# A change to a kernel

A Trainium2 kernel in raw Bass. Each change is traced through the code before it is run; then its result is given, and at the end why.

## The inputs

From the reference program:

~~~python
D_MODEL = 1024
BATCH = 1
SEQ = 512
DEPTH = 2
HEAD_DIM = 64
RET_HEADS = 8
DIL_HEADS = 8
SB_HEADS = D_MODEL // HEAD_DIM
RET_WIDTH = RET_HEADS * HEAD_DIM
DIL_WIDTH = DIL_HEADS * HEAD_DIM
SB_WIDTH = SB_HEADS * HEAD_DIM
HYB_IN = 4 * RET_WIDTH + 3 * DIL_WIDTH
D_FF = 2816
BLOCK = 128
RET_CHUNK = 128
RET_ROPE_THETA = 10000.0
ROPE_THETA = 500000.0
ROPE_DIM = HEAD_DIM // 4
DILATED_PATTERNS = ((128, 1), (512, 4), (2048, 16))
NORM_EPS = 1e-6
GN_EPS = 1e-5
N_EVEN = (DEPTH + 1) // 2
N_ODD = DEPTH // 2
MIX_WIDTH = D_MODEL
POOL_WIDTH = D_MODEL // 2
POOL_WINDOWS = (2, 4, 8, 16)
POOL_GROUPS = len(POOL_WINDOWS)
POOL_GC = POOL_WIDTH // POOL_GROUPS
NSA_HEADS = (MIX_WIDTH - POOL_WIDTH) // HEAD_DIM
KV_GROUPS = 2
HEADS_PER_GROUP = NSA_HEADS // KV_GROUPS
N_BRANCH = 3
CMP_LEN = 32
CMP_STRIDE = 16
SEL_LEN = 64
SEL_TOPN = 16
WINDOW = 512
Q_BLOCK = 128
D_FF_2 = 4 * D_MODEL
ROPE_THETA_2 = 10000.0
EPS = 1e-6
NEG = -1e30
FORCED_SCORE = 1e4
def setup_inputs(seed=0):
    out = dict(first_inputs(seed))
    for name, value in second_inputs(seed + 1).items():
        if name != "x":
            out[name + "_2"] = value
    return out
def setup_inputs(seed=0):
    import zlib
    import numpy as np
    out = dict(_drawn_inputs(seed))
    spreads = {}
    factors = {'ffn1_norm': 3.903,
     'ffn2_norm': 5.185,
     'ret_gn': 6.666,
     'final_norm': 2.67,
     'b_mod_2': 2.736,
     'norm1_2': 6.794,
     'q_norm_2': 8.0,
     'k_norm_2': 8.0}
    for name, (base, spread) in spreads.items():
        noise = np.random.default_rng([zlib.crc32(name.encode()), seed]).standard_normal(out[name].shape)
        drawn = base * np.exp(spread * noise) if base else spread * noise
        out[name] = __import__('jax').numpy.asarray(drawn.astype(out[name].dtype))
    for name, factor in factors.items():
        out[name] = (out[name] * factor).astype(out[name].dtype)
    return out
~~~

## The kernel

This version passes the check below. Parts that the changes do not touch are left out, as marked.

~~~python
import numpy as np
import concourse.bass as bass
from concourse import mybir
from contextlib import ExitStack
ALIGN = 32
F32, F32R = mybir.dt.float32, mybir.dt.float32r
ALU = mybir.AluOpType
ACT = mybir.ActivationFunctionType
AX = mybir.AxisListType
T = 512
KT = 8
RING = 4
AHEAD = 3
# ... lines 14 to 16 left out
F1_0, HYB, F2_0, F1_1, STICK, F2_1, NSA_0, REL_0, NSA_1, REL_1 = range(10)
# ... lines 18 to 22 left out
    def up(self, key, by=1):
        self.count += by
        if not self.counted:
            assert key not in self.at, key
            self.at[key] = self.count
        assert self.at[key] == self.count
        return self.sem, by
# ... lines 30 to 34 left out
    def then_inc(self, sem, by):
        return self
# ... lines 37 to 39 left out
    def wait_ge(self, sem, value):
        if self.passed.get(sem, 0) < value:
            self.passed[sem] = value
            if self.eng is not None:
                self.eng.wait_ge(sem, value)
    def table(self, name):
        if self.table_set != name and self.eng is not None:
            self.eng.preload_act_table_set(name)
        self.table_set = name
# ... lines 49 to 52 left out
    def activation(self, o, a, f, **kw):
        return self.eng.activation(o, a, f, **kw) if self.eng is not None else Blank()
    def tensor_tensor(self, o, a, b, f):
        return self.eng.tensor_tensor(o, a, b, f) if self.eng is not None else Blank()
    def scalar_tensor_tensor(self, o, a, s, b, f, g):
        return self.eng.scalar_tensor_tensor(o, a, s, b, f, g) if self.eng is not None else Blank()
    def tensor_scalar(self, o, a, s, t, f, g=None):
        if self.eng is None:
            return Blank()
        return self.eng.tensor_scalar(o, a, s, t, f) if g is None else self.eng.tensor_scalar(o, a, s, t, f, g)
# ... lines 63 to 70 left out
    def tensor_tensor_scan(self, *a):
        return self.eng.tensor_tensor_scan(*a) if self.eng is not None else Blank()
    def tensor_copy(self, o, a):
        return self.eng.tensor_copy(o, a) if self.eng is not None else Blank()
    def memset(self, o, v):
        return self.eng.memset(o, v) if self.eng is not None else Blank()
# ... lines 77 to 83 left out
    def add(self, ap, size, pooled=False):
        self.src.append((ap, size))
        if pooled:
            self.pooled.add(len(self.src) - 1)
        return len(self.src) - 1
def plan_ffn(stream, win, wout):
    steps, folds = [], [(c, k) for c in range(6) for k in range(9)]
    def fold(n):
        for _ in range(n):
# ... lines 93 to 123 left out
    before = gate_up(0, None)
    before = gate_up(1, before)
    down(0, before)
    before = gate_up(2, None)
# ... lines 128 to 135 left out
    def unit():
        at[0] += 1
        return stream.add(w[at[0] - 1], 1024)
    steps = []
# ... lines 140 to 169 left out
    def out(half, d):
        k = (4, 0)[half] * 128
        return ("out", half, d, stream.add(wo[d, :, k:k + 512], 512))
# ... lines 173 to 181 left out
def plan_stick(stream, w, wo):
    at = [0]
    def unit():
        at[0] += 1
        return stream.add(w[at[0] - 1], 1024, True)
    steps = []
# ... lines 188 to 191 left out
    for j in range(4):
        steps.append(("v", 1, j, unit()))
        if j == 0:
            steps.append(("v evac", 0))
# ... lines 196 to 245 stand in the diff
    return steps
def plan_nsa(stream, w, wo):
    at = [0]
    def unit():
        at[0] += 1
        return stream.add(w[at[0] - 1], 1024)
    def out(d, k, n):
        return ("out", d, k, n, stream.add(wo[d, :, k * 128:(k + n) * 128], n * 128))
    steps = [("kv", j, unit()) for j in range(4)]
# ... lines 255 to 302 left out
    steps = []
    def up(p, before):
        t0 = 0
        if p == 0:
            units = [stream.add(w1[t], 1024) for t in range(4)]
            steps.append(("first", units))
            steps.extend([("evac", 0, 0), ("evac", 0, 1), ("evac", 0, 2)])
            t0, before = 4, (0, 3)
        for t in range(t0, 8):
            steps.append(("up", p, t, stream.add(w1[8 * p + t], 1024)))
            if before:
                steps.append(("evac",) + before)
            before = (p, t)
        return before
# ... lines 317 to 325 left out
    before = up(0, None)
    before = up(1, before)
    down(0, before)
    before = up(2, None)
    down(1, before)
    before = up(3, None)
# ... lines 332 to 334 left out
def two_block_kernel(nc, ins, out):
    with ExitStack() as ctx:
# ... lines 337 to 352 left out
        ps = ctx.enter_context(nc.psum_tensor("ps", [128, 8, T], F32))
# ... lines 354 to 360 left out
        rstd = sb("rstd", [128, T])
# ... lines 362 to 367 left out
        one = sb("one", [128, 2])
# ... lines 369 to 380 left out
        tmp = sb("tmp", [128, slots, T], offset=slots_at)
# ... lines 382 to 384 left out
        def B(b):
            return ps[:, b, :]
        def S(i):
            return tmp[:, i, :]
        def Sr(i):
            return tmpr[:, i, :]
        def region(main, small_):
            return main.rearrange("p s c -> p (s c)"), small_
        def block_of(reg, hd, j):
            if j == 2:
                return reg[1][:, 256 * hd:256 * hd + 256]
            c = 1024 * hd + (0, 512, None, 896)[j]
            return reg[0][:, c:c + T - 128 * j]
        PSCOL = (0, 0, 0, 384)
        stream = Stream()
        steps = {
            F1_0: plan_ffn(stream, ins["f1i"][0], ins["f1o"][0]),
            HYB: plan_hyb(stream, ins["hyb"], ins["hybo"]),
            F2_0: plan_ffn(stream, ins["f2i"][0], ins["f2o"][0]),
            F1_1: plan_ffn(stream, ins["f1i"][1], ins["f1o"][1]),
            STICK: plan_stick(stream, ins["sb"], ins["sbo"]),
# ... lines 406 to 413 left out
        def signal(name):
            every.append(Signal(ctx.enter_context(nc.semaphore(name))))
            return every[-1]
# ... lines 417 to 425 left out
        unit = signal("pe_unit")
# ... lines 427 to 431 left out
        rstd_up, rstd_t_up = signal("dve_rstd"), signal("dve_rstd_t")
        a_hi, a_lo = signal("act_a_hi"), signal("dve_a_lo")
# ... lines 434 to 441 left out
        score, low, ex, den, soft = (signal("pe_score"), signal("dve_low"), signal("act_ex"), signal("dve_den"),
                                     signal("dve_soft"))
        soft_pool = signal("pool_soft")
        turn, tee_a, tee_v, val = signal("pe_turn"), signal("act_tee"), signal("dve_tee"), signal("pe_val")
        rz, r_val, r_sq, r_var, r_rs, r_y, r_fin = (signal("dve_rz"), signal("pe_rval"), signal("act_r_sq"),
                                                    signal("pe_r_var"), signal("act_r_rs"), signal("dve_r_y"),
                                                    signal("dve_r_fin"))
# ... lines 449 to 456 stand in the diff
        n_sq, n_var, n_rs, n_new, n_nrm, n_sn, n_rot = (signal("act_n_sq"), signal("dve_n_var"), signal("act_n_rs"),
                                                        signal("dve_n_new"), signal("dve_n_nrm"), signal("dve_n_sn"),
# ... lines 459 to 472 left out
        def lo_of(u):
            return w_lo_pool[u] if u in stream.pooled else w_lo[u]
# ... lines 475 to 481 stand in the diff
               STICK: region(tmp[:, 45:49, :], S(49)),
               NSA_0: region(tmp[:, 24:28, :], S(28))}
        TEE[NSA_1] = TEE[NSA_0]
        DIL_BIAS, NSA_BIAS = S(47), S(35)
        DEC = (S(48), S(49))
        GROUPS = ((3,), (2, 0), (1,))
        def q_slots(i):
            return 33 + 4 * (i % 2), 32 + 4 * (i % 2)
        def k_slots(i):
# ... lines 491 to 533 left out
        def last_add(s, d, half=1):
            p = {F1_0: 2, HYB: 1, F2_0: 2, F1_1: 2, STICK: 1, F2_1: 2, NSA_0: 6, REL_0: 3, NSA_1: 6}[s - 1]
            return (s - 1, p, d) if half or finish_halves(s, d) == WHOLE else (s - 1, p, d, "half")
        unit_at, bank_of = {}, {}
        def look_up():
            for s in steps:
                n = -1
                for step in steps[s]:
                    kind = step[0]
                    if kind == "first":
                        for m, u in enumerate(step[1:] if s in FFN else step[1]):
                            n += 1
                            bank_of[u] = n
                            unit_at[s, ("gate", "up")[m] if s in FFN else "up", 0, 0 if s in FFN else m] = u
                    elif kind in ("gate", "up", "down") and len(step) == 4:
                        n += 1
                        bank_of[step[3]] = n % (6 if s in FFN else 8)
                        unit_at[(s,) + step[:3]] = step[3]
                    elif kind == "gate":
                        bank_of[step[2]] = step[1] % 2
                        unit_at[s, "gate", step[1]] = step[2]
                    elif kind == "v":
                        unit_at[s, "v", step[1]] = step[3]
# ... lines 557 to 564 stand in the diff
                        unit_at[(s,) + step[:2]] = step[2]
                    elif kind == "out" and s in (HYB, STICK):
                        n += 1
                        _, half, d, u = step
                        unit_at[s, "out", half, d] = u
# ... lines 570 to 586 stand in the diff
            return small[:, n, 0:16] if what == "kv" else small[:, 9 + n, 0:2]
        def pe_program(pe):
            free = {b: [] for b in range(8)}
            def claim(b):
                for sig, key in free[b]:
                    pe.wait_ge(*sig[key])
                free[b] = []
            def h_of(s):
                return lambda k: (hh[:, k, :], hl[:, k, :], h_hi, (s, k), h_lo, (s, k))
# ... lines 596 to 598 left out
            def product(b, u, mov, ks, start, stop, at=0):
                c = u % RING
                for n, k in enumerate(ks):
                    mh, ml, sig_h, key_h, sig_l, key_l = mov(k)
                    w = slice((k - at) * 128, (k - at + 1) * 128)
                    pe.wait_ge(*w_hi[u])
                    pe.wait_ge(*sig_h[key_h])
                    pe.matmul(B(b), wh[:, c, w], mh, start=start and n == 0, stop=False)
                    pe.wait_ge(*lo_of(u))
                    pe.matmul(B(b), wl[:, c, w], mh, start=False, stop=False)
                    pe.wait_ge(*sig_l[key_l])
                    m = pe.matmul(B(b), wh[:, c, w], ml, start=False, stop=stop and n == len(ks) - 1)
                return m
# ... lines 612 to 649 left out
            def triangle_turn(s, i, z, hd, kts, b, sig, c0=0):
                for kt in kts:
                    c = c0 + PSCOL[kt]
                    for t in range(kt, 4):
                        src = block_of(z, hd, 3 - t)[:, kt * 128:(kt + 1) * 128]
                        m = pe.transpose(ps[:, b, c + (t - kt) * 128:c + (t - kt + 1) * 128], src, ident[:, :])
                return m
            def values(o, tees, v, start, stop):
                for kt in range(4):
                    for hd in range(2):
                        m = pe.matmul(ps[64 * hd:64 * hd + 64, o, kt * 128:T], v(kt, hd), block_of(tees, hd, kt),
                                      start=start and kt == 0, stop=stop and kt == 3)
                return m
# ... lines 663 to 704 left out
            def hyb(s):
                for step in steps[s]:
# ... lines 707 to 721 left out
                    elif kind == "score":
# ... lines 723 to 738 left out
                        else:
                            for g, js in enumerate(((0,), (1, 3), (2,))):
                                bs = ((2, 3), (4, 5), (2, 3))[g]
# ... lines 742 to 750 left out
                    elif kind == "turn":
# ... lines 752 to 763 left out
                        triangle_turn(s, i, Z[s][0], 1, (2,), 0, turn, 256).then_inc(*turn.up((s, i, 4)))
                        free[0] = [(tee_a, (s, i, 4))]
                    elif kind == "val":
                        i = step[1]
                        pe.wait_ge(*tee_a[s, i, 4])
                        pe.wait_ge(*v_up[s, 0, 3])
                        claim(6)
                        values(6, TEE[s], lambda kt, hd: vd[:, kt, (2 * i + hd) * 64:(2 * i + hd) * 64 + 64],
                               True, True).then_inc(*val.up((s, i)))
# ... lines 773 to 789 left out
                    elif kind == "gate":
# ... lines 791 to 793 left out
                        product(b, u, h_of(s), range(KT), True, True).then_inc(*unit.up(u))
                        free[b] = [(g_up, n)]
                    elif kind == "out":
                        _, half, d, u = step
                        out_proj(s, u, d, range(4 - 4 * half, 8 - 4 * half), half)
            def stick(s):
                for step in steps[s]:
                    kind = step[0]
                    if kind == "v":
                        _, half, j, u = step
                        bks = [4 * half + t for t in range(4)]
                        tokens(s, j, u, bks)
                        if j == 3:
                            for t in range(4):
# ... lines 808 to 826 stand in the diff
                        pe.wait_ge(*qk_lo_pool[s, i, 0])
# ... lines 828 to 834 stand in the diff
                            c = PSCOL[3 - t]
                            pair_product([ps[:, b, c:c + n] for b in bs], q, slice(t * 128, n), k, slice(0, n), t != 0, False,
                                         skip_group_check=True)
                        for t in group:
                            c = PSCOL[3 - t] + t * 128
                            for hd in range(2):
                                m = pe.matmul(ps[:, bs[hd], c:c + 128], masks[:, 1, :], masks[:, 0, :], start=False,
# ... lines 842 to 873 stand in the diff
            def norm_halves(s):
                pe.wait_ge(*filled["ones"])
# ... lines 876 to 898 left out
            def nsa(s):
                l = (s - NSA_0) // 2
                norm_halves(s)
                for step in steps[s]:
# ... lines 903 to 910 left out
                    elif kind == "gates":
                        u = step[1]
                        claim(0)
                        product(0, u, h_of(s), range(KT), True, True).then_inc(*unit.up(u))
# ... lines 915 to 1064 left out
            def rel(s):
                norm_halves(s)
                for step in steps[s]:
                    kind = step[0]
                    if kind == "first":
# ... lines 1070 to 1084 left out
                        for t, (b, u) in enumerate(four):
                            product(b, u, h_of(s), range(KT - 2, KT), False, True).then_inc(*unit.up(u))
                            free[b] = [(sq_up, (s, 0, t))]
                    elif kind == "up":
# ... lines 1089 to 1091 left out
                        product(b, u, h_of(s), range(KT), True, True).then_inc(*unit.up(u))
                        free[b] = [(sq_up, (s, p, t))]
                    elif kind == "down":
# ... lines 1095 to 1097 left out
                        product(b, u, a_of(s, p), range(KT), True, True).then_inc(*unit.up(u))
# ... lines 1099 to 1103 left out
            stick(STICK)
            ffn(F2_1)
            nsa(NSA_0)
            rel(REL_0)
            nsa(NSA_1)
# ... lines 1109 to 1114 stand in the diff
                n = stream.src[u][1]
                act.wait_ge(*raw_in[u % RING][u])
                if u >= RING:
                    act.wait_ge(*unit[u - RING])
                act.activation(wh[:, u % RING, 0:n], raw[:, u % RING, 0:n], ACT.Copy).then_inc(*w_hi.up(u))
            def norm_tile(s, d):
# ... lines 1121 to 1124 left out
                act.activation(hh[:, d, :], x[:, d, :], ACT.Copy, scale=gains[:, gain_of[s], d:d + 1]).then_inc(*h_hi.up((s, d)))
# ... lines 1126 to 1128 left out
            def sum_tile(s, d):
# ... lines 1130 to 1135 left out
                if s == NSA_0:
                    if 3 <= d < 6:
                        act.wait_ge(*ssum2_up[d - 3])
                    for n, c in enumerate(finish_halves(s, d)):
                        act.activation(S(square2_slot(d))[:, c], x[:, d, c], ACT.Square,
                                       scale=gains[:, 6, d:d + 1]).then_inc(*square2.up((s, d, n)))
# ... lines 1142 to 1148 left out
            def norm(s, b, b_t=None):
# ... lines 1150 to 1152 left out
                act.activation(S(41), B(b), ACT.Sqrt, bias=eps[:, 0:1]).then_inc(*root.up((s, 0)))
                if b_t is not None:
                    act.wait_ge(*msq_t[s])
                    act.activation(rstd_t[:, :], ps[:, b_t, 0:8], ACT.Sqrt, bias=eps[:, 0:1]).then_inc(*root_t.up(s))
            def norm_halves(s):
                act.table(EXP)
                if s == NSA_0:
                    for n, c in enumerate(HALVES):
                        act.wait_ge(*h_fine["var", n])
                        act.activation(S(32)[:, c], S(32)[:, c], ACT.Ln).then_inc(*root.up((s, n)))
# ... lines 1163 to 1173 left out
            def modulated(s):
                l, half = (s - NSA_0) // 2, (s - NSA_0) % 2
                act.wait_ge(*mod_done[2 * l + half, 1])
                for d in range(KT):
                    parts = HALVES if d == 0 else WHOLE
                    for n, c in enumerate(parts):
                        act.wait_ge(*h_scaled[s, d, n])
                        i = act.activation(hh[:, d, c], S(scaled_slots(d)[0])[:, c], ACT.Identity,
                                           scale=mod[:, l, 3 * half + 1, d:d + 1], bias=mod[:, l, 3 * half, d:d + 1])
# ... lines 1183 to 1190 left out
            def mix(s, slot, b, ready):
                act.wait_ge(*ready)
                act.activation(a0h[:, slot, :], B(b), ACT.Copy).then_inc(*a_hi.up((s, 0, slot)))
# ... lines 1194 to 1213 left out
            def hyb(s):
                for step in steps[s]:
# ... lines 1216 to 1220 left out
                    elif kind == "v evac":
                        half = step[1]
                        act.wait_ge(*rstd_t_up[s])
                        act.wait_ge(*unit[unit_at[s, "v", half]])
                        for t in range(4):
                            act.activation((vd, vr)[half][:, t, :], B(4 * half + t), ACT.Copy,
                                           scale=rstd_t[:, 2 * t:2 * t + 1]).then_inc(*v_up.up((s, half, t)))
# ... lines 1228 to 1258 left out
                    elif kind == "rval":
                        i = step[1]
                        if i == 4:
                            act.wait_ge(*val[s, 3])
                        act.wait_ge(*r_val[i])
                        act.activation(r_y_of(i), B(6 + i % 2), ACT.Square).then_inc(*r_sq.up(i))
                    elif kind == "var":
# ... lines 1266 to 1268 left out
                        act.activation(r_y_of(i), B(4), ACT.Ln, bias=eps[:, 1:2]).then_inc(*r_rs.up((i, 0)))
                        act.wait_ge(*r_rs[i, 0])
                        act.activation(r_y_of(i), r_y_of(i), ACT.Exp, scale=-0.5).then_inc(*r_rs.up((i, 1)))
# ... lines 1272 to 1278 left out
                    elif kind == "fin":
                        i = step[1]
                        act.wait_ge(*r_fin[i])
                        act.activation(a0h[:, i - 4, :], r_y_of(i), ACT.Copy).then_inc(*a_hi.up((s, 0, i - 4)))
# ... lines 1283 to 1286 left out
            def stick(s):
                for step in steps[s]:
# ... lines 1289 to 1293 left out
                    elif kind == "v evac":
                        half = step[1]
                        act.wait_ge(*rstd_t_up[s])
                        act.wait_ge(*unit[unit_at[s, "v", half]])
# ... lines 1298 to 1336 stand in the diff
                        tile(s + 1, step[2])
            def nsa(s):
                norm_halves(s)
                modulated(s)
                act.table(EXP)
                for step in steps[s]:
# ... lines 1343 to 1345 left out
                    elif kind in ("kv norm", "q norm"):
                        what = kind[:-5]
                        act.wait_ge(*unit[unit_at[s, "v", int(what == "q")]])
                        n, b0, o = (256, 0, 0) if what == "kv" else (512, 4, 4)
                        for t in range(4):
# ... lines 1351 to 1354 left out
                            if what == "kv":
                                act.activation(vsw[:, t, :], ps[:, t, 256:512], ACT.Copy).then_inc(*v_up.up((s, 0, t)))
                        norm_root(s, what)
                    elif kind == "turn kv":
# ... lines 1359 to 1361 left out
                        act.activation(kTh[:, :, t * 128:(t + 1) * 128], ps[:, b, 0:256].rearrange("p (n t) -> p n t", t=128),
                                       ACT.Copy).then_inc(*kt_hi.up((s, t)))
                    elif kind == "gates":
                        weights(step[1] + AHEAD)
                        act.wait_ge(*unit[step[1]])
                        act.activation(gate_row_s[0:32, :], ps[0:32, 0, :], ACT.Copy).then_inc(*gate_row.up(s))
                    elif kind == "gate turn":
                        act.wait_ge(*gate_t_mm[s])
                        act.activation(gate_s[:, :].rearrange("p (t c) -> p t c", c=24),
                                       ps[:, 3, 0:128].rearrange("p (t c) -> p t c", c=32)[:, :, 0:24], ACT.Exp,
                                       scale=-1.0).then_inc(*gate_ex.up(s))
                    elif kind == "window":
                        weights(step[2] + AHEAD)
                    elif kind == "copies":
                        kv = step[1]
                        b = (0, 3)[kv]
                        act.wait_ge(*unit[unit_at[s, "window", kv]])
# ... lines 1379 to 1387 left out
                    elif kind == "squeeze":
# ... lines 1389 to 1391 left out
                        act.activation(tmp[ROWS[kv], SIL, 256:320], ps[ROWS[kv], (1, 3)[kv], 0:64], ACT.Exp,
                                       scale=-1.0).then_inc(*sig_ex.up((s, kv)))
# ... lines 1394 to 1517 left out
        def dve_program(dve):
            def weights(u):
                if u >= units or u in stream.pooled:
                    return
                n = stream.src[u][1]
                c = u % RING
                dve.wait_ge(*w_hi[u])
                if u >= RING:
                    dve.wait_ge(*unit[u - RING])
                dve.tensor_tensor(wl[:, c, 0:n], raw[:, c, 0:n], f32(wh[:, c, 0:n]), ALU.subtract).then_inc(*w_lo.up(u))
# ... lines 1528 to 1533 left out
            def add(s, p, d, u, scale, last):
                b = bank_of[u]
                dve.wait_ge(*unit[u])
                if last and d == KT - 1 and s + 1 >= NSA_0:
                    for n, c in enumerate(HALVES):
                        dve.scalar_tensor_tensor(x[:, d, c], ps[:, b, c], scale, x[:, d, c], ALU.mult, ALU.add).then_inc(
                            *x_add.up((s, p, d) if n else (s, p, d, "half")))
                else:
                    dve.scalar_tensor_tensor(x[:, d, :], B(b), scale, x[:, d, :], ALU.mult, ALU.add).then_inc(*x_add.up((s, p, d)))
                if last:
                    norm_lo(s + 1, d)
# ... lines 1545 to 1614 left out
            def mix_lo(s, slot, src):
                dve.wait_ge(*a_hi[s, 0, slot])
                dve.tensor_tensor(a0l[:, slot, :], src, f32(a0h[:, slot, :]), ALU.subtract).then_inc(*a_lo.up((s, 0, slot)))
# ... lines 1618 to 1628 left out
            def hyb(s):
                shuf_r = [(i + 16) % 32 for i in range(32)]
                shuf_d = [(i + 8) % 16 if i < 16 else i for i in range(32)]
                for step in steps[s]:
# ... lines 1633 to 1686 left out
                    elif kind == "score":
# ... lines 1688 to 1694 left out
                        for g, js in enumerate(((0,), (1, 3), (2,))):
                            bs = ((2, 3), (4, 5), (2, 3))[g]
                            dve.wait_ge(*score[s, i, g])
# ... lines 1698 to 1706 left out
                    elif kind == "gate":
# ... lines 1708 to 1710 left out
                        dve.tensor_tensor(sg[:, n, :], B(n % 2), rstd[:, :], ALU.mult).then_inc(*g_up.up(n))
                    elif kind == "fin":
# ... lines 1713 to 1718 left out
                        mix_lo(s, i - 4, r_y_of(i))
                    elif kind == "out":
                        weights(step[3] + AHEAD)
# ... lines 1722 to 1727 stand in the diff
                for step in steps[s]:
                    kind = step[0]
                    if kind == "v":
                        weights(step[3] + AHEAD)
# ... lines 1732 to 1790 stand in the diff
                        _, half, d = step
                        add(s, half, d, unit_at[s, "out", half, d], 1.0, half == 1)
# ... lines 1793 to 1801 left out
            def modulated(s):
                l, half = (s - NSA_0) // 2, (s - NSA_0) % 2
                for d in range(KT):
# ... lines 1805 to 1819 left out
                    dve.tensor_tensor(hl[:, d, :], S(j), f32(hh[:, d, :]), ALU.subtract).then_inc(*h_lo.up((s, d)))
# ... lines 1821 to 2085 left out
        def pool_program(pool):
            def weights(u):
                if u not in stream.pooled:
                    return
                n, c = stream.src[u][1], u % RING
                pool.wait_ge(*w_hi[u])
                pool.wait_ge(*unit[u - RING])
                pool.tensor_tensor(wl[:, c, 0:n], raw[:, c, 0:n], f32(wh[:, c, 0:n]), ALU.subtract).then_inc(*w_lo_pool.up(u))
# ... lines 2094 to 2142 left out
            def hyb(s):
                for step in steps[s]:
                    kind = step[0]
                    if kind == "norm":
                        pool.wait_ge(*tab_in["rope"]["rope"])
                        pool.wait_ge(*rstd_up[s, 0])
                        for i in (2, 3, 0, 1):
                            pool.tensor_tensor(tabs[:, i, :], tabs[:, i, :], rstd[:, :], ALU.mult).then_inc(*tabs_up.up(i))
# ... lines 2151 to 2159 left out
                        tile(s + 1, step[2])
            def stick(s):
                for step in steps[s]:
# ... lines 2163 to 2169 stand in the diff
                        hi, lo = (q_slots, k_slots)[w](i)
                        pool.wait_ge(*qk_hi[s, i, w])
                        pool.tensor_tensor(Sr(lo), S(lo), f32(Sr(hi)), ALU.subtract).then_inc(*qk_lo_pool.up((s, i, w)))
# ... lines 2173 to 2270 left out
        def sp_program(sp):
            def weights(u):
                if u >= units:
                    return
                src, n = stream.src[u]
                if u >= RING:
                    sp.wait_ge(*lo_of(u - RING))
                sp.dma_start(raw[:, u % RING, 0:n], src).then_inc(*raw_in[u % RING].up(u, 16))
            def mod_load(f, n):
# ... lines 2280 to 2282 left out
                sp.dma_start(S(43 + n % 3), ins["w_mod"][l, k * 128:(k + 1) * 128, c * T:(c + 1) * T]).then_inc(
                    *mod_in[n % 3].up((f, n), 16))
            def table(name, dst, src, key):
                sp.dma_start(dst, src).then_inc(*tab_in[name].up(key, 16))
# ... lines 2287 to 2323 left out
            def stick(s):
                for step in steps[s]:
                    kind = step[0]
                    if kind == "v":
                        weights(step[3] + LEAD)
# ... lines 2329 to 2335 stand in the diff
            def nsa(s):
                l = (s - NSA_0) // 2
# ... lines 2338 to 2340 left out
                table("rope2", S(38), ins["rope2"], s)
                table("gain", tmp[:, 39, 0:256], ins["qk_gain"][l], s)
                table("nsm", nsm[:, 0:292], ins["nsa_small"][l], s)
                table("w1", tmp[:, 24:28, :], ins["cmp_w1"][l].rearrange("p a j e -> p (a j e)").rearrange("p (s c) -> p s c", c=T), s)
# ... lines 2345 to 2485 left out
    for kind, p in HYB_UNITS:
# ... lines 2487 to 2504 left out
        kc, ks, kw, vc, vs, vw = [kv[:, i * 128:(i + 1) * 128] for i in range(6)]
# ... lines 2506 to 2543 left out
~~~

## The check

Each version is built for the chip and then run in the instruction-level simulator with its race detector on. The run must end, and the outputs must be finite and agree with the reference within bounds. A version can fail by a data race, a semaphore race, a deadlock, NaN or inf, wrong values, a read of memory that it has not written, or a refusal by the build. The simulator fills memory that was never written with NaN and refuses most reads of bytes that still belong to an earlier tile.

## Change 1, to the kernel above

~~~diff
--- before.py
+++ after.py
@@ -196,50 +196,27 @@
     def out(half, d):
         k = half * 512
         return ("out", half, d, stream.add(wo[d, :, k:k + 512], 512))
-    for i in range(11):
-        dense = i < 8
-        if dense:
-            steps.append(("q", i, unit()))
-        elif i == 8:
-            steps.append(out(0, 0))
-        elif i == 9:
-            steps += [out(0, 3), out(0, 4), ("add", 0, 3)]
+    for i in range(10):
+        steps += [("q", i, unit())] if i < 8 else [out(0, 4 * i - 32), out(0, 4 * i - 31), ("add", 0, 4 * i - 32)]
         if i == 0:
             steps.append(("v evac", 1))
-        if i >= 3:
-            steps.append(("val", i - 3))
+        if i >= 2:
+            steps.append(("turn", i - 2))
+        if i < 8:
+            steps.append(("split", i, 0))
+        else:
+            steps.append(("add", 0, 4 * i - 31))
         if 1 <= i <= 8:
-            steps.append(("ch", i - 1, 0))
-        if 2 <= i <= 9:
-            steps.append(("turn", i - 2, 0))
-        if dense:
-            steps.append(("split", i, 0))
-            u = unit()
-            steps.append(("ka", i, u))
-        elif i == 8:
-            steps += [("add", 0, 0), out(0, 1)]
-        elif i == 9:
-            steps += [out(0, 5), ("add", 0, 4), out(0, 6), ("add", 0, 5)]
+            steps += [("ch", i - 1, g) for g in range(3)]
+        steps += [("k", i, unit())] if i < 8 else [out(0, 4 * i - 30), out(0, 4 * i - 29)]
         if 1 <= i <= 8:
-            steps.append(("sub", i - 1, 0))
-            steps.append(("ch", i - 1, 1))
-        if dense:
-            steps.append(("kb", i, u))
-        elif i == 8:
-            steps += [("add", 0, 1), out(0, 2)]
-        if 2 <= i <= 9:
-            steps.append(("turn", i - 2, 1))
-        if 1 <= i <= 8:
-            steps.append(("sub", i - 1, 1))
-            steps.append(("ch", i - 1, 2))
-        if dense:
-            steps.append(("split", i, 1))
-        elif i == 8:
-            steps.append(("add", 0, 2))
-        elif i == 9:
-            steps += [out(0, 7), ("add", 0, 6), ("add", 0, 7)]
-        if 1 <= i <= 8:
-            steps.append(("sub", i - 1, 2))
+            steps += [("sub", i - 1, g) for g in range(3)]
+        if i < 8:
+            steps += [("k evac", i), ("split", i, 1)]
+        if i >= 2:
+            steps.append(("val", i - 2))
+        if i >= 8:
+            steps += [("add", 0, 4 * i - 30), ("add", 0, 4 * i - 29)]
     for d in range(KT):
         steps += [out(1, d)] + ([("add", 1, d - 1)] if d else [])
     steps.append(("add", 1, 7))
@@ -449,8 +426,8 @@
         g_up, g_silu = signal("dve_g"), signal("act_g_silu")
         mask_up = signal("dve_mask")
         qk_up = signal("dve_qk")
-        s_cap, s_ln, s_suf, s_sub, s_ex = (signal("dve_s_cap"), signal("act_s_ln"), signal("dve_s_suf"),
-                                           signal("dve_s_sub"), signal("act_s_ex"))
+        s_stay, s_left, s_take, s_zero = (signal("act_s_stay"), signal("dve_s_left"), signal("dve_s_take"),
+                                          signal("dve_s_zero"))
         half_msq2, h_scaled, h_fine, root2, k_up = (signal("pe_msq2"), signal("dve_h_scaled"), signal("dve_h_fine"),
                                                     signal("act_root2"), signal("act_k"))
         mean_v = signal("dve_mean")
@@ -475,7 +452,7 @@
         vr, vd, sg, tabs = (tmp[:, 4 * i:4 * i + 4, :] for i in range(4, 8))
         vs = tmp[:, 16:24, :].rearrange("p (t a) d -> p t (a d)", a=2)
         Z = {HYB: [region(tmp[:, 42:46, :], S(46))] * 2,
-             STICK: [region(tmp[:, 40:44, :], S(44)), region(tmp[:, 27:31, :], S(31))],
+             STICK: [region(tmp[:, 40:44, :], S(44))],
              NSA_0: [region(tmp[:, 38:42, :], S(42)), region(tmp[:, 43:47, :], S(47))]}
         Z[NSA_1] = Z[NSA_0]
         TEE = {HYB: region(mix_tmp[:, 0:4, :], mix_tmp[:, 8, :]),
@@ -557,8 +534,8 @@
                     elif kind == "rope":
                         unit_at[s, "rope", step[1], step[2]] = step[3]
                         bank_of[step[3]] = step[2]
-                    elif s == STICK and kind in ("q", "kb"):
-                        unit_at[s, "qk", step[1], int(kind == "kb")] = step[2]
+                    elif s == STICK and kind in ("q", "k"):
+                        unit_at[s, "qk", step[1], int(kind == "k")] = step[2]
                     elif kind in ("kv", "q"):
                         unit_at[s, "v", int(kind == "q")] = step[2]
                     elif kind in ("window", "pooled"):
@@ -570,17 +547,17 @@
                         if s == HYB:
                             bank_of[u] = (0, 1, 2, 3, 5)[n % 5]
                         else:
-                            bank_of[u] = 0 if n < 4 else (2, 3, 4, 5, 0)[n % 5]
+                            bank_of[u] = (0, 7, 0, 1, 0, 7, 0, 2)[d] if half == 0 else (3, 4, 5, 0, 1, 2)[d % 6]
                     elif kind == "out":
                         n += 1
                         _, d, k, _, u = step
                         unit_at[s, "out", k, d] = u
                         bank_of[u] = (0, 7)[n % 2] if k < 6 else (0, 2, 3, 4, 5)[n % 5]
         look_up()
-        def group_of(reg, hd, g):
-            if g == 2:
-                return reg[1][:, 256 * hd:256 * hd + 256]
-            return reg[0][:, 1024 * hd + 512 * g:1024 * hd + 512 * g + 512]
+        STICK_BANKS = ((6, 7), (2, 3), (4, 5))
+        def left_of(hd, g, t):
+            c = PSCOL[3 - t]
+            return tmp[:, 25 + 2 * (g % 2) + hd, c:c + (t + 1) * 128]
         def small_at(what, n):
             if what == "q":
                 return small[:, 3 + 2 * n:5 + 2 * n, :].rearrange("p a c -> p (a c)")
@@ -808,19 +785,12 @@
                                 free[bks[t]] = [(v_up, (s, half, t))]
                     elif kind == "norm":
                         norm(s, 6, 7)
-                    elif kind == "q":
+                    elif kind in ("q", "k"):
                         _, i, u = step
-                        claim(0)
-                        product(0, u, h_of(s), range(KT), True, True).then_inc(*unit.up(u))
-                        free[0] = [(qk_up, (i, 0))]
-                    elif kind == "ka":
-                        _, i, u = step
-                        claim(0)
-                        product(0, u, h_of(s), range(KT // 2), True, False)
-                    elif kind == "kb":
-                        _, i, u = step
-                        product(0, u, h_of(s), range(KT // 2, KT), False, True).then_inc(*unit.up(u))
-                        free[0] = [(qk_up, (i, 1))]
+                        b = int(kind == "k")
+                        claim(b)
+                        product(b, u, h_of(s), range(KT), True, True).then_inc(*unit.up(u))
+                        free[b] = [(qk_up, (i, b))]
                     elif kind == "ch":
                         _, i, g = step
                         group = GROUPS[g]
@@ -828,7 +798,7 @@
                         pe.wait_ge(*qk_lo_pool[s, i, 1])
                         pe.wait_ge(*mask_up[0])
                         q, k = ([Sr(n) for n in slots_of(i)] for slots_of in (q_slots, k_slots))
-                        bs = ((2, 3), (4, 5))[(3 * i + g) % 2]
+                        bs = STICK_BANKS[g]
                         claim(bs[0]), claim(bs[1])
                         for t in group:
                             n = (t + 1) * 128
@@ -842,32 +812,31 @@
                                               stop=t == group[-1], skip_group_check=True)
                         m.then_inc(*score.up((s, i, g)))
                         for hd in range(2):
-                            free[bs[hd]] = [(s_sub, (i, g, hd))]
+                            free[bs[hd]] = [(s_stay, (i, g, hd))]
                     elif kind == "turn":
-                        _, i, hd = step
+                        i = step[1]
                         pe.wait_ge(*consts["ident"]["ident"])
-                        pe.wait_ge(*s_ex[i, 2, hd])
-                        z = Z[s][i % 2]
-                        if hd == 1:
-                            claim(1)
-                            triangle_turn(s, i, z, 0, (2,), 1, turn)
-                            triangle_turn(s, i, z, 1, (2,), 1, turn, 256).then_inc(*turn.up((s, i, 4)))
-                            free[1] = [(tee_a, (s, i, 4))]
-                        claim(6)
-                        triangle_turn(s, i, z, hd, (0,), 6, turn).then_inc(*turn.up((s, i, 2 * hd)))
-                        free[6] = [(tee_v, (s, i, 2 * hd))]
-                        claim(7)
-                        triangle_turn(s, i, z, hd, (1, 3), 7, turn).then_inc(*turn.up((s, i, 2 * hd + 1)))
-                        free[7] = [(tee_a, (s, i, 2 * hd + 1))]
+                        pe.wait_ge(*s_take[i, 2, 1])
+                        z, n = Z[s][0], 0
+                        for hd in range(2):
+                            for kts, b in (((0,), 2 + 2 * hd), ((1, 3), 3 + 2 * hd)):
+                                claim(b)
+                                triangle_turn(s, i, z, hd, kts, b, turn).then_inc(*turn.up((s, i, n)))
+                                free[b] = [(tee_v if n in (1, 3) else tee_a, (s, i, n))]
+                                n += 1
+                        claim(1)
+                        triangle_turn(s, i, z, 0, (2,), 1, turn)
+                        triangle_turn(s, i, z, 1, (2,), 1, turn, 256).then_inc(*turn.up((s, i, 4)))
+                        free[1] = [(tee_a, (s, i, 4))]
                     elif kind == "val":
                         i = step[1]
-                        pe.wait_ge(*tee_a[s, i, 3])
-                        pe.wait_ge(*tee_v[s, i, 2])
+                        pe.wait_ge(*tee_a[s, i, 4])
+                        pe.wait_ge(*tee_v[s, i, 3])
                         pe.wait_ge(*v_up[s, 1, 3])
-                        claim(1)
-                        values(1, TEE[s], lambda kt, hd: vs[:, kt, (2 * i + hd) * 64:(2 * i + hd) * 64 + 64],
+                        claim(6)
+                        values(6, TEE[s], lambda kt, hd: vs[:, kt, (2 * i + hd) * 64:(2 * i + hd) * 64 + 64],
                                True, True).then_inc(*val.up((s, i)))
-                        free[1] = [(a_lo, (s, 0, i))]
+                        free[6] = [(a_lo, (s, 0, i))]
                     elif kind == "out":
                         _, half, d, u = step
                         out_proj(s, u, d, range(4 * half, 4 * half + 4), half)
@@ -1109,6 +1078,7 @@
             rel(REL_1)
         def act_program(act):
             SILU, SQRT, EXP = "silu_and_others", "sqrt_and_others", "natural_log_exp_and_others"
+            SIGMOID = "sigmoid_and_others"
             def weights(u):
                 if u >= units:
                     return
@@ -1298,39 +1268,31 @@
                         for t in range(4):
                             act.activation(vs[:, t, half * T:(half + 1) * T], B(4 * half + t), ACT.Copy,
                                            scale=rstd_t[:, 2 * t:2 * t + 1]).then_inc(*v_up.up((s, half, t)))
-                    elif kind in ("q", "kb"):
+                    elif kind in ("q", "k"):
                         weights(step[2] + AHEAD)
                     elif kind == "split":
                         _, i, w = step
                         qk_split(s, i, w, qk_up[i, w])
                     elif kind == "ch":
                         _, i, g = step
-                        act.table(EXP)
+                        act.table(SIGMOID)
                         w = (512, 512, 256)[g]
+                        act.wait_ge(*score[s, i, g])
                         for hd in range(2):
-                            l = tmp[:, 25 + hd, 0:w]
-                            act.wait_ge(*s_cap[i, g, hd])
-                            act.activation(l, l, ACT.Exp).then_inc(*s_ln.up((i, g, hd, 0)))
-                            act.wait_ge(*s_ln[i, g, hd, 0])
-                            act.activation(l, l, ACT.Ln, bias=1.0).then_inc(*s_ln.up((i, g, hd, 1)))
-                    elif kind == "sub":
-                        _, i, g = step
-                        for hd in range(2):
-                            z = group_of(Z[s][i % 2], hd, g)
-                            act.wait_ge(*s_sub[i, g, hd])
-                            act.activation(z, z, ACT.Exp).then_inc(*s_ex.up((i, g, hd)))
+                            if g == 2 or i:
+                                act.wait_ge(*s_take[(i, 0, hd) if g == 2 else (i - 1, 1, hd) if g else (i - 1, 2, hd)])
+                            act.activation(tmp[:, 25 + 2 * (g % 2) + hd, 0:w], ps[:, STICK_BANKS[g][hd], 0:w], ACT.Sigmoid,
+                                           scale=-1.0).then_inc(*s_stay.up((i, g, hd)))
                     elif kind == "turn":
-                        _, i, hd = step
-                        if hd == 0 and i:
+                        i = step[1]
+                        if i:
                             act.wait_ge(*val[s, i - 1])
-                        if hd == 1:
-                            act.wait_ge(*turn[s, i, 4])
-                            act.activation(TEE[s][1], B(1), ACT.Copy).then_inc(*tee_a.up((s, i, 4)))
-                        act.wait_ge(*turn[s, i, 2 * hd + 1])
-                        act.activation(TEE[s][0][:, 1024 * hd + 512:1024 * hd + 1024], B(7),
-                                       ACT.Copy).then_inc(*tee_a.up((s, i, 2 * hd + 1)))
+                        for n in (0, 2, 4):
+                            act.wait_ge(*turn[s, i, n])
+                            o = TEE[s][0][:, 512 * n:512 * n + 512] if n < 4 else TEE[s][1]
+                            act.activation(o, B((2, 3, 4, 5, 1)[n]), ACT.Copy).then_inc(*tee_a.up((s, i, n)))
                     elif kind == "val":
-                        mix(s, step[1], 1, val[s, step[1]])
+                        mix(s, step[1], 6, val[s, step[1]])
                     elif kind == "out":
                         weights(step[3] + AHEAD)
                     elif kind == "add" and step[1] == 1:
@@ -1722,6 +1684,19 @@
                     elif kind == "add":
                         _, half, d = step
                         add(s, half, d, unit_at[s, "out", half, d], 1.0, half == 1)
+            def qk_evac(i, w):
+                u = unit_at[STICK, "qk", i, w]
+                o = (q_slots, k_slots)[w](i)[1]
+                if i >= 2:
+                    dve.wait_ge(*score[STICK, i - 2, 2])
+                dve.wait_ge(*mask_up[0])
+                dve.wait_ge(*rstd_up[STICK, 0])
+                dve.wait_ge(*unit[u])
+                if w == 0:
+                    m = dve.scalar_tensor_tensor(S(o), B(0), 0.125, rstd[:, :], ALU.mult, ALU.mult)
+                else:
+                    m = dve.tensor_tensor(S(o), B(1), rstd[:, :], ALU.mult)
+                m.then_inc(*qk_up.up((i, w)))
             def stick(s):
                 dve.wait_ge(*tab_in["sbmask"]["sbmask"])
                 dve.tensor_copy(masks[:, :, :].rearrange("p a b -> p (a b)"), tmp[:, 32, 0:256]).then_inc(*mask_up.up(0))
@@ -1732,59 +1707,47 @@
                     elif kind == "norm":
                         norm(s)
                         norm_t(s)
-                    elif kind in ("q", "kb"):
-                        _, i, u = step
-                        w = int(kind == "kb")
-                        weights(u + AHEAD)
-                        o = (q_slots, k_slots)[w](i)[1]
-                        if i >= 2:
-                            dve.wait_ge(*score[s, i - 2, 2])
-                        if i == w == 0:
-                            dve.wait_ge(*mask_up[0])
                         dve.wait_ge(*rstd_up[s, 0])
-                        dve.wait_ge(*unit[u])
-                        if w == 0:
-                            m = dve.scalar_tensor_tensor(S(o), B(0), 0.125, rstd[:, :], ALU.mult, ALU.mult)
-                        else:
-                            m = dve.tensor_tensor(S(o), B(0), rstd[:, :], ALU.mult)
-                        m.then_inc(*qk_up.up((i, w)))
-                    elif kind == "ch":
-                        _, i, g = step
-                        w = (512, 512, 256)[g]
-                        bs = ((2, 3), (4, 5))[(3 * i + g) % 2]
-                        dve.wait_ge(*score[s, i, g])
                         for hd in range(2):
-                            dve.tensor_scalar(tmp[:, 25 + hd, 0:w], ps[:, bs[hd], 0:w], 30.0, None,
-                                              ALU.min).then_inc(*s_cap.up((i, g, hd)))
+                            for j in range(4):
+                                n = T - 128 * j
+                                m = dve.memset(block_of(Z[s][0], hd, j)[:, n - 1:n], 0.0)
+                        m.then_inc(*s_zero.up(0))
+                    elif kind == "q":
+                        weights(step[2] + AHEAD)
+                        qk_evac(step[1], 0)
+                    elif kind == "k":
+                        weights(step[2] + AHEAD)
+                    elif kind == "k evac":
+                        qk_evac(step[1], 1)
                     elif kind == "sub":
                         _, i, g = step
-                        w = (512, 512, 256)[g]
-                        bs = ((2, 3), (4, 5))[(3 * i + g) % 2]
-                        if g == 0 and i >= 2:
-                            dve.wait_ge(*turn[s, i - 2, 3])
+                        if g == 0 and i:
+                            dve.wait_ge(*turn[s, i - 1, 4])
                         for hd in range(2):
-                            reg = Z[s][i % 2]
-                            z, zb = group_of(reg, hd, g), ps[:, bs[hd], 0:w]
-                            dve.wait_ge(*s_ln[i, g, hd, 1])
-                            dve.tensor_tensor(z, zb, tmp[:, 25 + hd, 0:w], ALU.max).then_inc(
-                                *s_suf.up((i, g, hd, "top")))
-                            dve.wait_ge(*s_suf[i, g, hd, "top"])
+                            dve.wait_ge(*s_stay[i, g, hd])
+                            for t in GROUPS[g]:
+                                o = left_of(hd, g, t)[:, ::-1]
+                                m = dve.tensor_tensor_scan(o, o, one[:, 0:1].to_broadcast([128, (t + 1) * 128]), 1.0, ALU.mult,
+                                                           ALU.mult)
+                            m.then_inc(*s_left.up((i, g, hd)))
+                            dve.wait_ge(*s_left[i, g, hd])
                             for t in GROUPS[g]:
                                 n = (t + 1) * 128
-                                o = block_of(reg, hd, 3 - t)[:, ::-1]
-                                m = dve.tensor_tensor_scan(o, one[:, 0:1].to_broadcast([128, n]), o, 0.0, ALU.mult, ALU.add)
-                            m.then_inc(*s_suf.up((i, g, hd)))
-                            dve.wait_ge(*s_suf[i, g, hd])
-                            dve.tensor_tensor(z, zb, z, ALU.subtract).then_inc(*s_sub.up((i, g, hd)))
+                                left = left_of(hd, g, t)
+                                m = dve.tensor_tensor(block_of(Z[s][0], hd, 3 - t)[:, 0:n - 1], left[:, 1:n], left[:, 0:n - 1],
+                                                      ALU.subtract)
+                            m.then_inc(*s_take.up((i, g, hd)))
                     elif kind == "turn":
-                        _, i, hd = step
-                        if hd == 0 and i:
+                        i = step[1]
+                        if i:
                             dve.wait_ge(*val[s, i - 1])
-                        dve.wait_ge(*turn[s, i, 2 * hd])
-                        dve.tensor_scalar(TEE[s][0][:, 1024 * hd:1024 * hd + 512], B(6), 1.0, None,
-                                          ALU.mult).then_inc(*tee_v.up((s, i, 2 * hd)))
+                        for n in (1, 3):
+                            dve.wait_ge(*turn[s, i, n])
+                            dve.tensor_scalar(TEE[s][0][:, 512 * n:512 * n + 512], B((2, 3, 4, 5)[n]), 1.0, None,
+                                              ALU.mult).then_inc(*tee_v.up((s, i, n)))
                     elif kind == "val":
-                        mix_lo(s, step[1], B(1))
+                        mix_lo(s, step[1], B(6))
                     elif kind == "out":
                         weights(step[3] + AHEAD)
                     elif kind == "add":
@@ -2163,7 +2126,7 @@
                     kind = step[0]
                     if kind == "v":
                         weights(step[3] + AHEAD)
-                    elif kind in ("q", "kb"):
+                    elif kind in ("q", "k"):
                         weights(step[2] + AHEAD)
                     elif kind == "split":
                         _, i, w = step
@@ -2329,7 +2292,7 @@
                     elif kind == "norm":
                         sp.wait_ge(*msq[s, 0])
                         table("sbmask", tmp[:, 32, 0:256], ins["sbmask"], "sbmask")
-                    elif kind in ("q", "kb"):
+                    elif kind in ("q", "k"):
                         weights(step[2] + LEAD)
                     elif kind == "out":
                         weights(step[3] + LEAD)
~~~

### Trace

1. The hunks, in order.
- `plan_stick`: q, turn, split, three `ch`, k, three `sub`, `k evac`, split and val per round. Half-0 outs come in pairs at i=8,9.
- Signals: `s_cap/s_ln/s_suf/s_sub/s_ex` become `s_stay/s_left/s_take/s_zero`.
- `Z[STICK]`: one region, slots 40-44.
- `look_up`: key `kb` becomes `k`; new out banks; `STICK_BANKS`; `left_of` in slots 25-28.
- PE: q in bank 0, k in bank 1, scores in 6,7/2,3/4,5, turns in 2-5 and 1, values in 6.
- ACT: sigmoid table, `s_stay`, tees 0,2,4.
- DVE: `qk_evac`, eight memsets, product scans, differences, tees 1,3.
- Pool and SP: kind renamed.

2. Does the arithmetic hold? Old weight: exp(z − inclusive suffix sum of softplus). New: stay = sigmoid(−z), left = inclusive suffix product, weight = left[j+1] − left[j]. The scan gives `(o * state) * 1` from 1.0 over `[:, ::-1]`, so the product runs from the last column down. It writes each element over the one just read, in the same order. The last column would be 1 − left[n−1]; the memset makes it 0. That is right if the mask excludes the diagonal; the contents of `sbmask` are not printed.

3. Are the zeroed columns the right ones? For hd=0: j=0 column 511, j=1 column 512+383, j=2 column 255 of slot 44, j=3 column 896+127. Differences write `0:n-1`, so nothing overwrites them. Slot 41 held the root that `norm` reads, and `dve.wait_ge(*rstd_up[s, 0])` stands before the memsets. Nobody waits on `s_zero`. PE waits on `s_take[i, 2, 1]`, raised by a later instruction of the same Vector queue, which the PSUM page of the Trainium skill calls strict FIFO; the unsignalled first scan of group (2, 0) relies on the same order.

4. Are slots 25-28 reused safely? Groups 0 and 2 use 25,26; group 1 uses 27,28. ACT for g=2 waits on `s_take[i,0,hd]`, for g=1 on `(i-1,1,hd)`, for g=0 on `(i-1,2,hd)`. Each names the last reader of its slot, so bytes are protected. The g=2 wait ties ACT's `ch` to DVE's `sub` of the same i, which matters for queue order below.

5. Is the single Z region protected? `sub` g=0 with i>0 waits on `turn[s, i - 1, 4]`, the last transpose increment of i−1. PE transposes end in program order, so all reads of Z are over.

6. Banks in a middle round, i=4. q4 in bank 0 claims `qk_up (3,0)`. Turn 2 claims 2-5, each freed by `s_stay` of ch 2, and bank 1, freed by `qk_up (3,1)`. ch 3 claims 6 (`a_lo` of val 1), 7 (`s_stay`), and 2-5 (tees 0-3 of turn 2). k4 in bank 1 claims `tee_a (2,4)`. val 2 claims bank 6, freed by `s_stay (3,0,0)`. The readers named match: ACT reads 2,4,1 and DVE reads 3,5. No bank is left open.

7. Is the order of queues free of cycles, weights included? Per round i the lists run:
- ACT: q weights, turn i−2, split q, `ch` (i−1, 0..2), `weights(k+3)`.
- DVE: q evac, turn i−2, `weights(k+3)`, `sub` (i−1, 0..2), k evac.

DVE's `weights` begins `if u >= units or u in stream.pooled: return`, then `dve.wait_ge(*w_hi[u])`. `w_hi[u]` is incremented only by ACT's `act.activation(wh...)`, at ACT's own step of the same kind. The question is whether DVE's k step can ever have an unpooled unit.

8. Unit numbers. `unit()` passes `True`, so v, q and k units are pooled. `out` uses `stream.add(wo[d, :, k:k + 512], 512)`, unpooled. Call q0 = U; then k_i = U+2i+1, q_i = U+2i, and out(0,0) = U+16.
- i=0: k0+3 = U+4 = q2, pooled, return.
- i=5: k5+3 = U+14 = q7, pooled, return.
- i=6: k6+3 = U+16 = out(0,0), unpooled, so DVE waits for `w_hi[U+16]`.

9. Follow i=6. ACT raises `w_hi[U+16]` at its k6 step, since that is its `weights(step[2] + AHEAD)` with AHEAD=3; q6 gives U+15 = k7. Before k6 ACT must pass ch(5,0), ch(5,1), ch(5,2). ch(5,0) waits on `s_take[4,2,hd]` and ch(5,1) on `s_take[4,1,hd]`, both done in round 5. ch(5,2) waits on `s_take[5,0,hd]`. That comes from DVE `sub` (5,0), which in the list follows `("k", 6, u)`. DVE stands at k6 on `w_hi[U+16]`. ACT waits for DVE and DVE waits for ACT.

10. Could something break the ring? `wait_ge` skips only a value already passed by that same engine; `w_hi[U+16]` is a count not yet reached. `s_take[5,0]` has not been passed either. Both programs are in-order instruction streams, and both walk `steps[s]`. Lines 1289-1293 are left out, but the printed branches for `ch` and `k` are complete. For rounds 1 to 5 the pooled return on DVE hides the hazard: Pool takes the `w_hi` wait, and Pool has no `sub`. So the run reaches round 6 and stops.

11. Later places. At i=8 the list has ch 7, then out(0,2), out(0,3), then `sub` 7: DVE would wait for `w_hi` of out(0,5) before `sub` (7,0), the same cycle. Out banks: 7 for out(0,1) is read by add(0,1) before `sub` 7, and ch 7 claims it, assuming the left-out `out_proj` names `x_add`; half 1 in 3,4,5,0,1,2 follows tees and adds, with no conflict. The sigmoid table contains the function; Copy is filler in every set, by the Trainium skill's page "ScalarE: Activation LUTs".

12. Weighing. Arithmetic, slot reuse and banks close on named waits. The cycle of step 9 depends on no timing: it is met on every schedule at i=6, before any output is written. The forecast is a hang between ACT at ch(5,2) and DVE at k6.

Verdict before the run: it deadlocks (chance of passing: 4 in 100).

### Result

The version deadlocked.

~~~text
DeadlockException: Deadlock detected!
simulate(): machine quiescent with 11 timeline(s) still parked — deadlock:
  Core 0: ACT waits for DVE, DVE waits for ACT.
  Core 0: ACT is stuck at I-24730 (Activation, kernel.py:54): dve_s_take (Sem203) is 30 and must be >= 31. DVE I-20597 (TensorTensor, kernel.py:56) would add 1, but comes 3 instructions after I-20592, where DVE is stuck; 17 more instructions would add to it.
  Core 0: DVE is stuck at I-20592 (TensorTensor, kernel.py:56): act_w_hi (Sem144) is 272 and must be >= 273. ACT I-24735 (Activation, kernel.py:54) would add 1, but comes 3 instructions after I-24730, where ACT is stuck; 289 more instructions would add to it.
  Core 0: PL is stuck at I-27296 (TensorTensor, kernel.py:56): act_qk_hi (Sem177) is 29 and must be >= 30. ACT I-24737 (Activation, kernel.py:54) would add 1, but comes 4 instructions after I-24730, where ACT is stuck; 10 more instructions would add to it.
  Core 0: PE is stuck at I-9701 (EventSemaphore, just before kernel.py:52): dve_s_
~~~

## Trying a fix

Step 9 found it: five rounds of six increments leave `dve_s_take` at 30, so 31 is `s_take[5, 0, 0]`; `act_w_hi` 273 is out(0, 0). A repair must let ACT reach its round-6 `k` before `ch` (5, 2); moving that step also mends step 11's round 8. The message is cut at PE.

~~~diff
--- before.py
+++ after.py
@@ -208,8 +208,8 @@
             steps.append(("add", 0, 4 * i - 31))
         if 1 <= i <= 8:
-            steps += [("ch", i - 1, g) for g in range(3)]
+            steps += [("ch", i - 1, g) for g in range(2)]
         steps += [("k", i, unit())] if i < 8 else [out(0, 4 * i - 30), out(0, 4 * i - 29)]
         if 1 <= i <= 8:
-            steps += [("sub", i - 1, g) for g in range(3)]
+            steps += [("ch", i - 1, 2)] + [("sub", i - 1, g) for g in range(3)]
         if i < 8:
             steps += [("k evac", i), ("split", i, 1)]
~~~

ACT now issues the weight copies before `ch` (i-1, 2), so DVE passes `k`, or the second pair of outs, and reaches `sub` (i-1, 0), which needs only an earlier `s_stay`. PE computes k before the third score group; its banks 4 and 5 still wait for the tees. Signal and unit orders stay the same. Left-out code and later phases that the deadlock hid, wrong values included, are the remaining risk. Chance of passing: 85 in 100.

The patched version passed the check.

The run confirms that the hang is gone in the simulator; the patched version was not run on a chip. The move cures the fault in rounds 6, 7 and 8, though no run tested rounds 7 and 8 alone. It gives up issuing the three score groups together ahead of k. "A repair must" is too strict: moving DVE's `weights` call at `k` behind `sub` (5, 0) would break the round-6 ring as well. Another phrase is false: "needs only an earlier `s_stay`". For i above 1, `sub` (i-1, 0) also waits for `turn[s, i - 2, 4]`, raised earlier in PE's round.

## Why change 1 failed

The deciding rule comes from the code: each engine walks its steps in list order, and a wait holds everything behind it, so no ring can close while every wait's producer stands at an earlier list entry, or at the same one with no ring inside that entry. A wait on a later entry closes a ring only where something at or ahead of its producer waits, directly or through other engines, for work behind that wait. `ch` (i-1, 2) waits on the later `sub` (i-1, 0) in every round, harmlessly until DVE's `k` step also waits for ACT; the patched order keeps that wait, but ACT's weight copies now stand ahead of it. Before the change, ACT's `ch` waited for `s_cap`, raised by DVE at the same entry, and the third group's `ch` came after `kb`. A chip would hang too (not run): the waits are real semaphore waits in in-order streams.

The trace in hindsight. The forecast was right, and by the real cause. Steps 8 and 9 decided it: the first unpooled target at a k step is where the ring closes.

Step 11's second cycle, at i=8, is real by the code, but the run stopped before reaching it. The patched version lacks it because `ch` (7, 2) now follows the two outs. The trace missed i=7, where DVE's `k` step waits for `w_hi` of out(0, 2) ahead of `sub` (6, 0) and the same cycle stands.

Step 2 left the contents of `sbmask` open, and step 11 assumed the left-out `out_proj`. The deadlock settles neither; the patched version's pass supports both only in the simulator. Step 3's reliance on queue order for unsignalled Vector instructions is likewise unsettled for a chip.

To carry over. When a step list is reordered so that one engine's prefetch wait stands ahead of work that the prefetch's producer needs, compute the prefetched unit for every trip, above all the last ones, where it crosses into a unit class handled by another engine.
